# A change to a kernel

A Trainium2 kernel in raw Bass. Each change is traced through the code before it is run; then its result is given, and at the end why.

## The inputs

From the reference program:

~~~python
D_MODEL = 2048
BATCH = 1
SEQ = 256
DEPTH = 2
PLE_DIM = 256
ROPE_THETA = 10000.0
NORM_EPS = 1e-6
Q_BLOCK = 128
NEG = -1e30
FORCE = 1e6
GLA_HEADS = 8
GLA_DK = 64
GLA_DV = 128
GLA_GATE_RANK = 16
GLA_TAU = 16.0
GLA_CHUNK = 64
MLA_HEADS = 8
MLA_Q_RANK = 512
MLA_KV_RANK = 512
MLA_NOPE = 128
MLA_ROPE = 64
MLA_V = 128
NSA_HEADS = 16
NSA_KV_GROUPS = 4
NSA_HPG = NSA_HEADS // NSA_KV_GROUPS
NSA_HEAD_DIM = 128
NSA_CMP_LEN = 32
NSA_CMP_STRIDE = 16
NSA_SEL_LEN = 64
NSA_SEL_TOPK = 16
NSA_WINDOW = 512
NSA_SEL_QCHUNK = 32
FFN_HIDDEN = -(-8 * D_MODEL // (3 * 256)) * 256
AB_SPLITS = (GLA_HEADS * GLA_DK, GLA_HEADS * GLA_DK, GLA_HEADS * GLA_DV, GLA_HEADS * GLA_DV,
             GLA_GATE_RANK, MLA_Q_RANK, MLA_KV_RANK, MLA_ROPE)
AB_IN = sum(AB_SPLITS)
AB_MIX = GLA_HEADS * GLA_DV + MLA_HEADS * MLA_V
NSA_KV_W = NSA_KV_GROUPS * NSA_HEAD_DIM
NSA_SPLITS = (NSA_HEADS * NSA_HEAD_DIM,) + (NSA_KV_W,) * 6 + (3 * NSA_HEADS,)
NSA_IN = sum(NSA_SPLITS)
~~~

The reference program's inputs, by name, type and shape:

~~~text
x: float32 [1, 256, 2048]
p: float32 [2, 1, 256, 256]
positions: int32 [1, 256]
ln_mix_pre: float32 [2, 2048]
ln_mix_post: float32 [2, 2048]
ln_ffn_pre: float32 [2, 2048]
ln_ffn_post: float32 [2, 2048]
ab_w_in: float32 [1, 2048, 4176]
gla_w_alpha_up: float32 [1, 16, 512]
gla_b_alpha: float32 [1, 512]
gla_norm_w: float32 [1, 128]
mla_q_norm_w: float32 [1, 512]
mla_w_uq: float32 [1, 512, 1536]
mla_kv_norm_w: float32 [1, 512]
mla_w_ukv: float32 [1, 512, 2048]
ab_w_out: float32 [1, 2048, 2048]
nsa_w_in: float32 [1, 2048, 5168]
nsa_b_gate: float32 [1, 48]
nsa_cmp_pos: float32 [1, 2, 32, 128]
nsa_cmp_w1: float32 [1, 2, 4096, 128]
nsa_cmp_w2: float32 [1, 2, 128, 128]
nsa_w_out: float32 [1, 2048, 2048]
ffn_w_gate: float32 [2, 2048, 5632]
ffn_w_up: float32 [2, 2048, 5632]
ffn_w_down: float32 [2, 5632, 2048]
ple_w_gate: float32 [2, 2048, 2048]
ple_b_gate: float32 [2, 2048]
ple_w_proj: float32 [2, 256, 2048]
~~~

## The kernel

This version passes the check below. Parts that the changes do not touch are left out, as marked.

~~~python
from contextlib import ExitStack
import numpy as np
import concourse.bass as bass
from concourse import mybir
from concourse.alu_op_type import AluOpType as ALU
F32 = mybir.dt.float32
F32R = mybir.dt.float32r
U32 = mybir.dt.uint32
I32 = mybir.dt.int32
ACT = mybir.ActivationFunctionType
AX = mybir.AxisListType
P = 128
D = 2048
SEQ = 256
NT = SEQ // P
# ... lines 16 to 33 left out
GROUPS = (4, 4, 3)
# ... lines 35 to 38 left out
OUTS, FFNS = (OUT0, OUT1), (FFN0, FFN1)
PROJ = tuple((f - 2, f - 1, f + FFN_SLOTS, f + FFN_SLOTS + 1) for f in FFNS)
# ... lines 41 to 47 left out
for _name, _k in (("mix0", 8), ("cqkv", 4), ("gla", 4), ("p0", 1), ("ffn0", 8), ("hid0", 22), ("ple0", 8),
# ... lines 49 to 109 left out
        self.eng, self.sem, self.n, self.i, self.per, self.base = eng, sem, 0, None, 0, 0
# ... lines 111 to 115 left out
        self.i, self.per, self.base = i, per, self.n
# ... lines 117 to 120 left out
def build(nc, T):
# ... lines 122 to 133 left out
    with ctx:
        at = [(nc.sbuf_base + 63) // 64 * 64]
# ... lines 136 to 184 left out
        qg, kg = zt("qg", 0, [P, NT, 512]), zt("kg", 4096, [P, NT, 512])
        vg, gg = zt("vg", 8192, [P, NT, 1024]), zt("gg", 16384, [P, NT, 1024])
# ... lines 187 to 192 left out
        qdT, kiT = zt("qdT", 36864, [P, 4, SEQ]), zt("kiT", 40960, [P, 4, SEQ])
        SS, oT = zt("SS", 45056, [P, 4, 3, P]), zt("oT", 51200, [P, 512])
# ... lines 195 to 212 left out
        MB = ctx.enter_context(nc.psum_tensor("MB", [P, 4, 512], F32))
# ... lines 214 to 256 left out
        COPY0 = {QG: (qg, 0), KG: (kg, 0), UKV: (Vm, 0), UKV + 1: (Vm, 512), VG: (vg, 0), VG + 1: (vg, 512),
# ... lines 258 to 264 left out
        def _(sp):
# ... lines 266 to 285 left out
            for n, s in enumerate((ZC0, ZC1, ZC2)):
                for j in range(4):
                    if n == 0:
                        c = slice(512 * j, 512 * j + 512)
# ... lines 290 to 302 left out
            for layer in range(2):
# ... lines 304 to 314 left out
                for g, n in enumerate(GROUPS):
                    b, p0 = ffn_base(layer, g), sum(GROUPS[:g])
                    with sp.Fori(0, n) as i:
                        k_units(i * 2 + b, wg[layer], i * 512 + 512 * p0)
                        k_units(i * 2 + (b + 1), wu[layer], i * 512 + 512 * p0)
                    with sp.Fori(0, 4) as i:
                        k_units(i + (b + 2 * n), wd[layer], i * 512, kc=n, c0=4 * p0, wrap=FFN)
# ... lines 322 to 390 left out
        def _(pe):
            mm = nc.tensor.matmul
            pstep = Steps(pe, pe_step)
# ... lines 394 to 403 left out
            def unit(s, j, X, kc=4, ncol=512, need=None, par=None, pos=None, banks=None, fine=False, mid=None, half=False):
# ... lines 405 to 409 left out
                def product(x, w, c, m):
                    chunk = max(pos, 0) * kc + c
                    return mm(bank(m), X[x][:, chunk, m * P:(m + 1) * P], w[:, k, c * ncol:(c + 1) * ncol],
# ... lines 413 to 423 left out
                if half:
# ... lines 425 to 441 left out
            def unit_t(s, X, x0):
# ... lines 443 to 445 left out
                for c in range(4):
                    for f in range(4):
# ... lines 448 to 450 left out
                        mm(o, hh, xh, start=(c == 0 and f % 2 == 0), stop=False, skip_group_check=True)
                        mm(o, hh, xl, start=False, stop=False, skip_group_check=True)
                        last = mm(o, ll, xh, start=False, stop=(c == 3), skip_group_check=True)
# ... lines 454 to 459 left out
            def mla_step(t):
# ... lines 461 to 464 left out
                if 2 <= t:
                    for b in range(2):
                        hd = 2 * (t - 2) + b
                        for m in range(NT):
                            for kt in range(m + 1):
                                p0 = (m + kt) * P
                                last = mm(MB[:, 2 * b + m, 384:512], Vm[:, kt, hd * P:(hd + 1) * P],
                                          PT0[:, b, p0:p0 + P], start=(kt == 0), stop=(kt == m))
# ... lines 473 to 476 left out
                            last = nc.tensor.transpose(MB[:, 2 + b, k * P:(k + 1) * P],
                                                       SP0[:, b, k * P:(k + 1) * P], ident[:, :])
                    last.then_inc(pt_done, 1)
                if t < MLA_STEPS:
                    for b in range(2):
                        hd = 2 * t + b
                        for m in range(NT):
                            o = MB[:, b, m * P:m * P + (m + 1) * P]
                            mm(o, QnT[:, hd, m * P:(m + 1) * P], KnT[:, hd, 0:(m + 1) * P],
                               start=True, stop=False)
                            last = mm(o, QrT[:, t, m * P:(m + 1) * P], KrZ[:, b, 0:(m + 1) * P],
                                      start=False, stop=True)
                    last.then_inc(s_done, 1)
            def nsa_step(t):
                if t == 0:
                    pe.wait_ge(kt_sb, 4)
                if 2 <= t:
                    g, j = (t - 2) // 4, (t - 2) % 4
                    pe.wait_ge(pt_sb, MLA_STEPS + t - 1)
                    pe.wait_ge(pct_sb, g + 1)
                    for m in range(NT):
                        o = MB[:, 2, m * P:(m + 1) * P]
                        mm(o, VB[:, g, j, :], PcT[:, g % 2, m * P:(m + 1) * P], start=True, stop=False)
                        for b, v in enumerate((vs, vw)):
                            for kt in range(m + 1):
                                p0 = (m + kt) * P
                                last = mm(o, v[:, kt, g * P:(g + 1) * P], PT1[:, b, p0:p0 + P],
                                          start=False, stop=(b == 1 and kt == m))
                    last.then_inc(pv_done, 1)
                if t in CP_STEP:
                    pe.wait_ge(cs_ok, CP_STEP[t] + 1)
                    for m in range(NT):
                        last = nc.tensor.transpose(MB[:, 3, m * P:(m + 1) * P],
                                                   Pc[:, m, :, :].rearrange("p j n -> p (j n)"), ident[:, :])
                    last.then_inc(cp_ps, 1)
                if t < NSA_STEPS:
                    g, j = t // 4, t % 4
                    if t:
                        pe.wait_ge(mx_ok, MLA_STEPS + t)
                    else:
                        pe.wait_ge(c2_v, 1)
                        pe.wait_ge(c2_a, 1)
                    for b in range(2):
                        for m in range(NT):
                            last = mm(MB[:, b, m * P:m * P + (m + 1) * P], QT[:, g % 2, j, m * P:(m + 1) * P],
                                      (ksT, kwT)[b][:, g, 0:(m + 1) * P], start=True, stop=True)
                    last.then_inc(s_done, 1)
                if 1 <= t <= NSA_STEPS:
                    pe.wait_ge(p_ok, t)
                    if t > 1:
                        pe.wait_ge(head_ok, t - 1)
                    pe.wait_ge(pct_sb, sum(c <= t for c in CP_STEP))
                    for b in range(2):
                        for k in range(3):
                            last = nc.tensor.transpose(MB[:, 2 + b, k * P:(k + 1) * P],
                                                       SP1[(t - 1) % 2][:, b, k * P:(k + 1) * P], ident[:, :])
                    last.then_inc(pt_done, 1)
            def four_heads(banks, src):
                for c in range(4):
                    for m in range(NT):
                        o = (c % 2) * SEQ + m * P
                        t = nc.tensor.transpose(banks(c // 2)[:, o:o + P], src(c, m), ident[:, :])
                return t
            def pair_of(hd):
                return hd // 2, slice(64 * (hd % 2), 64 * (hd % 2) + 64)
            def gla_gap(k):
                if k == 0:
                    pe.wait_ge(const_in, 16 * N_CONST)
                    for m in range(NT):
                        last = mm(MB[:, 2 + m, :], AL[0:17, m * P:(m + 1) * P], aw[0:17, :], start=True, stop=True)
                    last.then_inc(ga_ps, 1)
                if k == 1:
                    pe.wait_ge(ga_ok, 1)
                    for m in range(NT):
                        mm(MB[:, m, :], lt[:, :], loga[:, m, :], start=True, stop=True)
                        last = mm(MB[:, 2 + m, :], gt[:, :], loga[:, m, :], start=True, stop=True)
                    last.then_inc(gb_ps, 1)
                if k == 2:
                    pe.wait_ge(ge_v, 1)
                    four_heads(lambda b: MB[:, b, :], lambda c, m: qg[:, m, c * P:(c + 1) * P])
# ... lines 557 to 570 stand in the diff
                            last = mm(MB[:, 0, o:o + 2], loga[:, m, pr * P:(pr + 1) * P], endm[:, 0:P:64],
                                      start=True, stop=True)
# ... lines 573 to 587 stand in the diff
                    for m in range(NT):
                        for hd in range(8):
# ... lines 590 to 606 stand in the diff
                if op == "qt":
                    pe.wait_ge(qe_ok, g + 1)
                    four_heads(lambda b: PG[:, ob, b, :],
                               lambda c, m: zq[:, g % 2, m, c * P:(c + 1) * P]).then_inc(qt_ps, 1)
                if op == "cs":
                    pe.wait_ge(qt_sb, g + 1)
                    pe.wait_ge(c2_a, 1)
                    for m in range(NT):
                        for j in range(4):
                            o = m * 64 + j * 16
                            last = mm(PG[:, ob, 0, o:o + 16], QT[:, g % 2, j, m * P:(m + 1) * P],
                                      KcT[:, g, 0:16], start=True, stop=True)
                    last.then_inc(cs_ps, 1)
                if op == "st":
                    nsa_step(g)
            def gap(s, j):
                if (s, j) == (QG, 2):
                    pe.wait_ge(zn_ok, 1)
                    transpose_in(lambda c, m: zc[:, m, 16 + c * P:16 + (c + 1) * P], 4, TQ["cqkv"])
                    for m in range(NT):
                        last = nc.tensor.transpose(MB[0:16, 2, m * P:(m + 1) * P], zc[:, m, 0:16], ident[:, :])
                    last.then_inc(al_ps, 1)
                if (s, j) == (UQR + 2, 0):
                    pe.wait_ge(qr_ok, 1)
                    pe.wait_ge(kr_ok, 1)
                    pe.wait_ge(al_sb, 1)
                    pe.wait_ge(tx_lo, TQ["gla"])
                    four_heads(lambda b: MB[:, 2 + b, :], lambda c, m: qr[:, m, c * P:(c + 1) * P])
                    for m in range(NT):
                        last = nc.tensor.transpose(MB[:, 1, m * P:(m + 1) * P],
                                                   krd[:, m, :, :].rearrange("p a e -> p (a e)"), ident[:, :])
                    last.then_inc(qrt_ps, 1)
                if (s, j) in MLA_AT:
                    t = MLA_AT[(s, j)]
                    if t == 0:
                        pe.wait_ge(qrt_sb, 1)
                        pe.wait_ge(evac_a, UKK + 2)
                        pe.wait_ge(evac_v, UKK + 2)
                    if t == 2:
                        pe.wait_ge(evac_a, UKV + 2)
                        pe.wait_ge(evac_v, UKV + 2)
                    mla_step(t)
                if (s, j) in GLA_AT:
                    if GLA_AT[(s, j)] == 0:
                        pe.wait_ge(att_v, MLA_STEPS + 2)
                    gla_gap(GLA_AT[(s, j)])
                if (s, j) == (OUT0, 1):
                    pe.wait_ge(go_ok, 1)
                    transpose_in(lambda c, m: gg[:, m, c * P:(c + 1) * P], 4, TQ["gla"], 4)
                if (s, j) in PP_AT:
                    layer = PP_AT[(s, j)]
                    pe.wait_ge(pp_in, 16 * layer + 16)
                    transpose_in(lambda c, m: pp[:, m, c * P:(c + 1) * P], 1, TQ[f"p{layer}"], bank0=3 * layer)
                if (s, j) in KT_AT:
                    k = KT_AT[(s, j)]
                    pe.wait_ge(ke_ok, k + 1)
                    if k == 1:
                        pe.wait_ge(evac_a, SVC + 1)
                    if k:
                        pe.wait_ge(kt_sb, k)
                    four_heads(lambda b: MB[:, 2 + b, :], lambda c, m: KB[:, k % 2, m, c * P:(c + 1) * P])\
                        .then_inc(kt_ps, 1)
                if (s, j) == (SW1 + 1, 2):
                    pe.wait_ge(ge_ok, 1)
                    pe.wait_ge(tx_lo, TQ["p1"])
                    for kv in range(2):
                        last = nc.tensor.transpose(MB[:, 0, 64 * kv:64 * kv + 60], GU[:, kv, :], ident[0:60, 0:60])
                    last.then_inc(gl_ps, 1)
                if (s, j) == (SW1 + 2, 2):
                    pe.wait_ge(gl_ok, 1)
                    mm(MB[:, 0, 0:P], w2s[:, 0, :], GE[:, 0, :, :].rearrange("p g n -> p (g n)"), start=True, stop=True)
                    for g in range(4):
                        for jj in range(4):
                            last = mm(MB[32 * jj:32 * jj + 32, 1, g * P:(g + 1) * P], GE[:, 1, g, :], w2s[:, 1, :],
                                      start=True, stop=True)
                    last.then_inc(c2_ps, 1)
                for op, g in NSA_AT.get((s, j), ()):
                    nsa_op(op, g)
            def nsa_guard(s):
                g = s - (SQ + 2)
# ... lines 687 to 711 left out
            def crossing(pr, X, q, ready, need=None):
                unit(pr, 0, PX, kc=2, need=need, pos=-1, banks=lambda m: MB[:, 2 + m, :])
                banks_free(pr + 1)
                unit(pr + 1, 0, PX, kc=2, pos=-1, mid=(2, lambda: fresh_in(q, 0, ready)))
                def ready_and_free(b, m):
                    if b in (2, 3):
                        pe.wait_ge(evac_a, pr + 1)
                    ready(b, m)
                fresh_slot(pr + 2, X, q, ready_and_free)
# ... lines 721 to 739 left out
            for layer in range(2):
# ... lines 741 to 761 left out
                for s in range(s0 + 1 + 2 * layer, s0 + 4):
                    banks_free(s)
                    for j in range(4):
                        unit(s, j, XMID[layer], half=(s, j) == (s0 + 3, 3))
# ... lines 766 to 798 left out
                for j in range(4):
                    unit(d0 + 3, j, XMID[layer], kc=n, half=j == 3)
                crossing(PROJ[layer][2], XIN[layer], TQ[f"ple{layer}"], updated(20 * layer + 10))
                if layer == 1:
                    for s in range(GATE[1] + 1, GATE[1] + 4):
                        banks_free(s)
                        for j in range(4):
                            unit(s, j, XIN[1], half=(s, j) == (GATE[1] + 3, 3))
# ... lines 807 to 819 left out
                for s in range(L1 + 1, OUT1):
                    banks_free(s)
                    nsa_guard(s)
                    for j in range(units(s)):
                        if s == SW1:
# ... lines 825 to 828 left out
                            for l in range(16):
                                for part in range(2):
                                    last = mm(PG[0:60, s % 2, kv, 0:2 * P], BL[:, kv, 16 * k + l, part, :],
# ... lines 832 to 838 left out
        def _(act):
# ... lines 840 to 912 left out
            def gla_stage(k):
# ... lines 914 to 924 left out
                if k == 2:
                    act.wait_ge(gt_ps, 1)
                    A(flat(qdT[:, :, :]), flat(MB[:, 0:2, :]), ACT.Copy)
                    A(flat(kiT[:, :, :]), flat(MB[:, 2:4, :]), ACT.Copy).then_inc(gt_sb, 1)
# ... lines 929 to 1055 left out
            for layer in range(2):
# ... lines 1057 to 1078 left out
                pr, f0 = PROJ[layer], FFNS[layer]
                def proj_panel(i):
                    act.wait_ge(unit_done, U.end(pr[i]))
                    src = PG[:, pr[i] % 2, :, :] if i % 2 else MB[:, 2:4, :]
                    A(PJ[:, :, i * 512:i * 512 + 512], src, ACT.Copy).then_inc(evac_a, 1)
                split(pr[0], 0, 1024)
# ... lines 1085 to 1089 left out
                split(pr[1], 0, 1024)
# ... lines 1091 to 1170 left out
                split(pr[2], 0, 1024)
                down_panel(3, 2, d0)
                split(pr[3], 0, 1024)
# ... lines 1174 to 1207 left out
        def _(v):
# ... lines 1209 to 1265 left out
            def update(quarter):
                w = 512 if quarter else 256
                for c0 in range(512 * quarter, 512 * quarter + 512, w):
                    c = slice(c0, c0 + w)
# ... lines 1270 to 1272 left out
            def rope(src, dst, cos, sin, hd, done, par_sem):
                for m in range(NT):
                    n = 512 // (2 * hd)
                    a, b = (rt[:, k, :].rearrange("p (h x e) -> p h x e", x=2, e=hd) for k in range(2))
                    cs, sn = (t[:, m, ::64 // hd].rearrange("p (h x e) -> p h x e", h=1, x=1)
                              .broadcast_to([P, n, 2, hd]) for t in (cos, sin))
# ... lines 1279 to 1330 left out
            def gla_stage(k):
# ... lines 1332 to 1338 left out
                if k == 1:
# ... lines 1340 to 1344 left out
                    V.tensor_tensor(kinv[:, :, :], kg[:, :, :], kinv[:, :, :], ALU.mult)
                    v.wait_ge(ge_a, 3)
                    V.tensor_tensor(kg[:, :, :], kg[:, :, :], rt[:, :, :], ALU.mult).then_inc(ge_v, 1)
                if k == 3:
                    v.wait_ge(gd_sb, 1)
                    step(V.tensor_copy(SS[:, :, 0, :], MB[:, :, 0:P]))
                    for c in (1, 2):
                        for pr in range(4):
                            ins = V.scalar_tensor_tensor(SS[:, pr, c, :], SS[:, pr, c - 1, :], decs[:, pr, c:c + 1],
                                                         MB[:, pr, c * P:(c + 1) * P], ALU.mult, ALU.add)
# ... lines 1355 to 1527 left out
            def at_gap(k):
# ... lines 1529 to 1544 left out
                if k == (SW1 + 2, 2):
                    v.wait_ge(vb_zero, 1)
                    v.wait_ge(c2_ps, 1)
                    for jj in range(4):
                        r = slice(32 * jj, 32 * jj + 32)
# ... lines 1550 to 1615 left out
            for layer in range(2):
# ... lines 1617 to 1639 left out
                pr, f0 = PROJ[layer], FFNS[layer]
                s = s0 + 3
                def last_rows():
                    V.tensor_tensor(Fm[:, 1, 1536:D], PG[:, s % 2, 1, :], wbc[:, 1536:D], ALU.mult).then_inc(evac_v, 1)
                    split(pr[1], 0, 1024)
                    v.wait_ge(evac_v, s + 1)
                    v.sem_inc(evac_v, 2)
                split(pr[0], 0, 1024)
# ... lines 1648 to 1755 left out
                split(pr[2], 0, 1024)
                v.wait_ge(half_done, 2 * layer + 2)
                s, c = d0 + 3, slice(1536, D)
# ... lines 1759 to 1764 left out
                post_norm(f"fpost{layer}", lambda: split(pr[3], 0, 1024))
# ... lines 1766 to 1769 left out
                if layer == 1:
# ... lines 1771 to 1779 left out
                    s, c = gt0 + 3, slice(1536, D)
# ... lines 1781 to 1831 left out
~~~

## The check

Each version is built for the chip and then run in the instruction-level simulator with its race detector on. The run must end, and the outputs must be finite and agree with the reference within bounds. A version can fail by a data race, a semaphore race, a deadlock, NaN or inf, wrong values, a read of memory that it has not written, or a refusal by the build. The simulator fills memory that was never written with NaN and refuses most reads of bytes that still belong to an earlier tile. The race detector takes semaphore waits and drains, with what follows from them, as order. Queue order serves between TensorE's matmuls and transposes, except in the row-tile case below; on another engine it does not order a compute instruction's write after an earlier compute instruction's read, whatever the distance. It also counts as data races, when nothing orders them, two engines on one PSUM bank and 32-partition quadrant, reads included; two matmuls from different row tiles of one tiling mode into one bank and quadrant; and two Pool instructions in which different Q7 cores both read or both write the same 16 partitions, the cores being counted from each operand's start partition. A wait on an engine's compute instruction covers its earlier compute instructions. Most reads of SBUF or PSUM bytes last written under another tensor's name are refused, padding included.

## Change 1, to the kernel above

~~~diff
--- before.py
+++ after.py
@@ -557,14 +557,16 @@
                     four_heads(lambda b: MB[:, 2 + b, :], lambda c, m: kinv[:, m, c * P:(c + 1) * P]).then_inc(gt_ps, 1)
                 if k == 3:
                     pe.wait_ge(gt_sb, 1)
-                    for c in (0, 2, 1):
-                        r = slice(64 * (c % 2), 64 * (c % 2) + 64)
-                        if c == 1:
+                    for half in range(2):
+                        if half:
                             pstep(last)
-                        for hd in range(8):
-                            pr, rr = pair_of(hd)
-                            last = mm(MB[rr, pr, c * P:(c + 1) * P], kg[r, c // 2, hd * 64:(hd + 1) * 64],
-                               vg[r, c // 2, hd * P:(hd + 1) * P], start=True, stop=True)
+                        for c, p0 in ((0, 0), (1, 2), (0, 1), (1, 3), (2, 0), (2, 1)):
+                            r = slice(64 * (c % 2), 64 * (c % 2) + 64)
+                            p0 = (p0 + 2 * half) % 4
+                            for hd in (2 * p0, 2 * p0 + 1):
+                                pr, rr = pair_of(hd)
+                                last = mm(MB[rr, pr, c * P:(c + 1) * P], kg[r, c // 2, hd * 64:(hd + 1) * 64],
+                                          vg[r, c // 2, hd * P:(hd + 1) * P], start=True, stop=True)
                     for pr in range(4):
                         for m in range(NT):
                             o = 384 + 4 * pr + 2 * m
@@ -573,15 +575,16 @@
                     last.then_inc(gu_ps, 1)
                 if k == 4:
                     pe.wait_ge(gs_ok, 1)
-                    for odd in range(2):
-                        if odd:
+                    for k in range(8):
+                        if k == 4:
                             pstep(last)
-                        for m in range(NT):
-                            for hd in range(odd, 8, 2):
-                                pr, rr = pair_of(hd)
-                                last = mm(MB[:, 2 * m + hd // 4, (hd % 4) * P:(hd % 4 + 1) * P],
-                                          kiT[rr, pr, m * P:(m + 1) * P], qdT[rr, pr, m * P:(m + 1) * P],
-                                          start=True, stop=True)
+                        for odd in range(2):
+                            m, hd = (k // 4 + odd) % 2, 2 * (k % 4) + odd
+                            pr, rr = pair_of(hd)
+                            for o in (0, 64):
+                                c = slice(m * P + o, m * P + o + 64)
+                                last = mm(MB[o:o + 64, 2 * m + hd // 4, (hd % 4) * P + o:(hd % 4) * P + o + 64],
+                                          kiT[rr, pr, c], qdT[rr, pr, c], start=True, stop=True)
                     last.then_inc(at_ps, 1)
                 if k == 5:
                     pe.wait_ge(at_ok, 1)
@@ -590,17 +593,18 @@
                             e = hd % 4
                             mm(MB[:, 2 * m + hd // 4, e * P:(e + 1) * P], AT[m][:, hd // 4, e * P:(e + 1) * P],
                                vg[:, m, hd * P:(hd + 1) * P], start=(e == 0), stop=False, skip_group_check=True)
-                    for odd in range(2):
-                        if odd:
+                    for k in range(8):
+                        if k == 4:
                             pstep(last)
-                        for hd in range(odd, 8, 2):
+                        x = 2 * (k % 4)
+                        turn = [(1, x), (2, x + 1), (3, x + 1)] if k < 4 else [(1, x + 1), (2, x), (3, x)]
+                        for c, hd in turn:
                             pr, rr = pair_of(hd)
                             e = hd % 4
-                            for c in range(1, 4):
-                                q = slice(64 * (c % 2), 64 * (c % 2) + 64)
-                                last = mm(MB[q, 2 * (c // 2) + hd // 4, e * P:(e + 1) * P],
-                                          qdT[rr, pr, c * 64:(c + 1) * 64], SS[rr, pr, c - 1, :],
-                                          start=False, stop=True, skip_group_check=True)
+                            q = slice(64 * (c % 2), 64 * (c % 2) + 64)
+                            last = mm(MB[q, 2 * (c // 2) + hd // 4, e * P:(e + 1) * P],
+                                      qdT[rr, pr, c * 64:(c + 1) * 64], SS[rr, pr, c - 1, :],
+                                      start=False, stop=True, skip_group_check=True)
                     last.then_inc(go_ps, 1)
             def nsa_op(op, g):
                 ob = (SQ + 2 + g) % 2
~~~

### Trace

1. Hunks in order.
 - `k == 3`: the chunk loop `c in (0, 2, 1)` becomes two halves over six (c, p0) pairs. It touches `MB` banks 0-3, `kg`, `vg` and the step semaphore.
 - `k == 4`: full 128x128 products `kiT` x `qdT` become pairs of 64x64 diagonal products, and `k` is reused as a loop name. It touches `MB` banks 0-3.
 - `k == 5`: the state products are regrouped into eight turns of three, again reusing `k`. It touches `MB` banks 0-3, `qdT` and `SS`.
 - The waits on `gt_sb`, `gs_ok` and `at_ok` and the increments of `gu_ps`, `at_ps` and `go_ps` stay.

2. `k == 3`, coverage. Half 0 runs (0,0), (1,2), (0,1), (1,3), (2,0), (2,1). Half 1 adds 2 mod 4: (0,2), (1,0), (0,3), (1,1), (2,2), (2,3). So c=0 has p0 {0,1,2,3}, c=1 has {2,3,0,1} and c=2 has {0,1,2,3}. With `hd in (2 * p0, 2 * p0 + 1)` that gives 3 x 8 = 24 products, as before. `pair_of(hd)` gives pr = p0, so p0 is the bank.

3. `k == 3`, row tiles. The contraction rows are `r`: 0-63 for c = 0 and 2, 64-127 for c = 1. Do two row tiles meet in one bank and quadrant without a wait? In half 0, rows 0-63 write banks 0 and 1, and rows 64-127 write banks 2 and 3. In half 1, rows 0-63 write banks 2 and 3, and rows 64-127 write banks 0 and 1. Each bank changes row tile only across the halves, where `pstep(last)` stands. On the first trip `half` is 0, so `last` is not read before it is set. The step waits on the last product (c=2, p0=1). The Trainium skill's TensorE page says matmuls complete in program order, and the check lets a wait cover earlier instructions. The body of `Steps` is partly left out, but the old code used the same call to separate c=1 from c=0/2.

4. `k == 3`, tail. The `loga` products use 128 rows and write bank 0, columns 384 to 399. The last chunk product in bank 0 is (1,0) on rows 64-127. The old order also issued c=1 products in bank 0 before these with no step. A 128-row matmul and a 64-row one are not two row tiles of one tiling mode. Columns 0-383 are untouched, and `start=True` clears bits, not data. `gu_ps` is on the last of these, after everything V will read.

5. `k == 4`, name reuse. Does rebinding `k` enter a wrong branch? The loop leaves k = 7, and the next test `if k == 5` is false. In the k == 5 branch the loop also leaves 7, and the function ends after `then_inc(go_ps, 1)`. The test `if k == 4` selecting the branch has already been taken. The inner `if k == 4` fires once, on the fifth trip, with `last` set. The name does no harm.

6. `k == 4`, loop by hand.
 - k=0: (m 0, hd 0) bank 0; (m 1, hd 1) bank 2.
 - k=3: (0, 6) bank 1; (1, 7) bank 3.
 - k=4: (4//4+0)%2 = 1, hd 0, bank 2; (0, 1) bank 0.
 - k=7: (1, 6) bank 3; (0, 7) bank 1.
 
 All 16 (m, hd) pairs appear once. Even heads use rows 0-63 and odd heads rows 64-127. Before the step, even heads write banks 0 and 1 and odd heads banks 2 and 3; after it they swap. No bank sees both row tiles on one side of the step.

7. `k == 4`, shapes. For o=64, m=1: c = 192:256; the operands are 64 rows by 64 columns; the output is `MB[64:128, bank, e*128+64 : e*128+128]`, 64 partitions by 64 columns. Output start partition 0 or 64 matches a 64-wide column tile, the form k == 3 already used. Each output lies within one bank.

8. `k == 4`, bytes no longer written. The off-diagonal 64x64 blocks keep old data. The AT computation on V or ACT is left out; it may read whole 128x128 blocks. Are those bytes never written, or NaN? At k == 2 the transposes through `four_heads` write `o = (c % 2) * SEQ + m * P`, that is 0, 128, 256, 384, into banks 0 and 1 for `qg` and banks 2 and 3 for `kinv`: all 512 columns on all 128 partitions. k == 3 then overwrites columns 0-383 and a few past 384 in bank 0. So every byte was written under the name `MB`, with finite transposes, states or log sums.

9. Are those blocks needed? k == 5 adds `SS[rr, pr, c - 1, :]` for c = 1, 2, 3, one per 64-token chunk. Chunk 1 therefore gets chunk 0 through `SS`, and the within-block part must be zero across the 64-token boundary or it would count twice. The old kernel wrote nonzero products there and passed, so the hidden consumer must zero them. Multiplying a finite stale value by 0 gives 0, and a select ignores it. The exact instruction is not visible, so this remains the weaker point. The order of the stale writes before that read is kept: they precede the `at_ps` matmul on the same queue.

10. `k == 4` against V's earlier reads of `MB` for `SS`: `pe.wait_ge(gs_ok, 1)` still stands before the first write, and the new writes are a subset of the old ones.

11. `k == 5`, coverage. k=0: (1,0), (2,1), (3,1). k=3: (1,6), (2,7), (3,7). k=4: (1,1), (2,0), (3,0). k=7: (1,7), (2,6), (3,6). c=1 has even then odd heads; c=2 and 3 have odd then even: 24 in all, each once.

12. `k == 5`, row tiles. Before the step: even heads with c=1 write banks 0 and 1 (partitions 64-127); odd heads with c=2, 3 write banks 2 and 3. After the step: odd heads with c=1 write banks 0 and 1, even heads with c=2, 3 banks 2 and 3. No mix between steps.

13. `k == 5`, new neighbour. Products on rows 64-127 now follow the `AT` matmuls with no step; formerly only rows 0-63 did. For example (2,1) adds to bank 2, e=1, just written by `AT[1]`. The `AT` products contract over 128 rows, so they hold every row group and are of another tiling mode. The check's conflict needs different row tiles of one mode, and matmuls complete in order. The reverse adjacency, rows 64-127 then 128 rows in bank 0, was in the passing k == 3. This is the riskiest order in the change, but it meets no stated conflict.

14. `k == 5`, accumulation bits. `start=(e == 0)` on an M=128 product clears the whole bank in all four quadrants; e = 1 to 3 overwrite and set their bits. Each later product has `start=False` and adds, its bits being set. No start falls among them, so the new order changes only rounding at most.

15. Weighing. Every product but the off-diagonal blocks of `k == 4` is kept, within each branch each bank changes 64-row tile only across `pstep(last)`, and no wait or increment is lost. The riskiest new access is the whole-block read of the unwritten off-diagonal parts of `MB`, closed by the k == 2 `four_heads` writes over all 512 columns and by the zeroing that the `SS` terms require. Next is the 128-row to row-64 order in k == 5, closed by the difference of modes. The forecast is a pass.

Verdict before the run: it passes the check (chance of passing: 88 in 100).

### Result

The version passed the check.

## Why change 1 passed

A near version failed with a data race:

~~~text
PsumBankConflict: PSUM bank conflict (core 0): PE WRITE(MB) and the earlier PE WRITE(MB) both use PSUM bank 6, partitions 0-31, and nothing orders them: the earlier instruction is PE instruction #1223 and engine PE is only synchronized with PE instructions through #1196. PSUM collision: two Tensor Engine matmuls from different row tiles (stationary operands at SBUF partitions 64 and 0, tiling mode 64x64) write the same PSUM bank quadrant (partitions 0-63 and 0-63) without ordering. The PE array runs different row tiles of one tiling mode concurrently; on trn2 this is NRT error 1004 (PSUM_COLLISION) at 4 or more fp32 columns per matmul and silently wrong sums at 1-2 columns.
[cut]
~~~

From that version to this one:

~~~diff
--- before.py
+++ after.py
@@ -558,11 +558,14 @@
                 if k == 3:
                     pe.wait_ge(gt_sb, 1)
-                    for c, p0 in ((0, 0), (1, 2), (0, 1), (1, 3), (0, 2), (1, 0), (0, 3), (1, 1),
-                                  (2, 0), (2, 1), (2, 2), (2, 3)):
-                        r = slice(64 * (c % 2), 64 * (c % 2) + 64)
-                        for hd in (2 * p0, 2 * p0 + 1):
-                            pr, rr = pair_of(hd)
-                            mm(MB[rr, pr, c * P:(c + 1) * P], kg[r, c // 2, hd * 64:(hd + 1) * 64],
-                               vg[r, c // 2, hd * P:(hd + 1) * P], start=True, stop=True)
+                    for half in range(2):
+                        if half:
+                            pstep(last)
+                        for c, p0 in ((0, 0), (1, 2), (0, 1), (1, 3), (2, 0), (2, 1)):
+                            r = slice(64 * (c % 2), 64 * (c % 2) + 64)
+                            p0 = (p0 + 2 * half) % 4
+                            for hd in (2 * p0, 2 * p0 + 1):
+                                pr, rr = pair_of(hd)
+                                last = mm(MB[rr, pr, c * P:(c + 1) * P], kg[r, c // 2, hd * 64:(hd + 1) * 64],
+                                          vg[r, c // 2, hd * P:(hd + 1) * P], start=True, stop=True)
                     for pr in range(4):
                         for m in range(NT):
@@ -574,4 +577,6 @@
                     pe.wait_ge(gs_ok, 1)
                     for k in range(8):
+                        if k == 4:
+                            pstep(last)
                         for odd in range(2):
                             m, hd = (k // 4 + odd) % 2, 2 * (k % 4) + odd
@@ -590,8 +595,8 @@
                                vg[:, m, hd * P:(hd + 1) * P], start=(e == 0), stop=False, skip_group_check=True)
                     for k in range(8):
+                        if k == 4:
+                            pstep(last)
                         x = 2 * (k % 4)
-                        turn = [(1 + 2 * (k // 4), x), (3 - 2 * (k // 4), x + 1)]
-                        if k < 4:
-                            turn += [(2, x), (2, (x + 4) % 8 + 1)]
+                        turn = [(1, x), (2, x + 1), (3, x + 1)] if k < 4 else [(1, x + 1), (2, x), (3, x)]
                         for c, hd in turn:
                             pr, rr = pair_of(hd)
~~~

The fragile point is that a bank of `MB` has to change from one 64-row tile of the array to the other without overlap. On trn2, 64-row matmuls from SBUF rows 0-63 and 64-127 may run at once. Two of them on one PSUM bank and quadrant need a real order. That rule is in the check, the message and the Trainium skill's PSUM page.

The near version had no `pstep(last)` in any of the three branches. In `k == 3` it issued `(1, 2)` from rows 64-127 into `MB` bank 2. Then `(0, 2)` wrote the same bank from rows 0-63, for head 4 on output partitions 0-63. That fits the stationary partitions 64 and 0, the mode 64x64 and bank 6, taking bank 6 as `MB` bank 2, whose placement is not printed. The message does not name the lines. Its `k == 4` had the same shape: trip 0 puts head 1 in bank 2 and trip 4 puts head 0 there. `k == 3` runs first and is the likely pair.

Now each branch has two sides. In one side, rows 0-63 and rows 64-127 use different bank pairs or, in `k == 5`, heads of each parity keep to their own banks. The banks swap only after `pstep(last)`. The regrouped `turn` in `k == 5` was needed too: the near one sent both `(2, x)` and `(2, (x + 4) % 8 + 1)` to banks 2 and 3 in one side.

The trace in hindsight. The forecast was right. Steps 3, 6 and 12 decided it: they list the banks of each row tile on both sides of `pstep(last)`, and these recount correctly. Step 9 rested on the left-out reader of the `k == 4` products, and step 3 on the partly left-out body of `Steps`. The pass settles, for the check, that the off-diagonal blocks no longer written do no harm. It also settles that 128-row products next to 64-row ones on one bank raise no conflict there. On a chip, neither was run.

To carry over. When 64-row matmuls are interleaved so that both row tiles run together, list bank and output quadrant for each tile between two step waits. Among matmuls of one tiling mode, a bank and quadrant may change row tile only across a wait that covers the earlier matmul or an explicit drain.
